# A change to a kernel

A Trainium2 kernel in raw Bass. Each change is traced through the code before it is run; then its result is given, and at the end why.

## The inputs

From the reference program:

~~~python
D_MODEL = 1024
BATCH = 1
SEQ = 512
DEPTH = 1
ROPE_THETA = 10000.0
EPS = 1e-6
Q_BLOCK = 128
MLA_HEADS = 4
MLA_Q_RANK = 256
MLA_KV_RANK = 256
MLA_NOPE_DIM = 128
MLA_ROPE_DIM = 64
MLA_V_DIM = 128
DIFF_HEADS = 4
DIFF_QK_DIM = 64
DIFF_V_DIM = 2 * DIFF_QK_DIM
MIX_WIDTH = MLA_HEADS * MLA_V_DIM + DIFF_HEADS * DIFF_V_DIM
IN_SPLITS = (MLA_Q_RANK, MLA_KV_RANK, MLA_ROPE_DIM,
             DIFF_HEADS * 2 * DIFF_QK_DIM, DIFF_HEADS * 2 * DIFF_QK_DIM, DIFF_HEADS * DIFF_V_DIM)
IN_COLS = sum(IN_SPLITS)
N_GROUPS = 4
EXPERTS_PER_GROUP = 8
N_EXPERTS = N_GROUPS * EXPERTS_PER_GROUP
TOP_K = 2
D_EXPERT = 512
MOE_BLOCK = 128
MEM_LEN = 256
HEAD_DIM = 64
N_HEADS = D_MODEL // HEAD_DIM
N_KV_GROUPS = 4
HEADS_PER_GROUP = N_HEADS // N_KV_GROUPS
CMP_BLOCK = 32
CMP_STRIDE = 16
SEL_BLOCK = 64
SEL_TOP_N = 16
WINDOW = 512
SEL_Q_CHUNK = 16
CONV_CH = D_MODEL
CONV_WIDTH = 31
X_HEADS = 4
X_HEAD_DIM = D_MODEL // X_HEADS
D_FF = int(math.ceil(8 * D_MODEL / 3 / 256)) * 256
def setup_inputs(seed=0):
    out = dict(first_inputs(seed))
    for name, value in second_inputs(seed + 1).items():
        if name != "x":
            out[name + "_2"] = value
    return out
def setup_inputs(seed=0):
    import zlib
    import numpy as np
    out = dict(_drawn_inputs(seed))
    spreads = {}
    factors = {'norm1_g': 8.0,
     'q_a_norm_g': 8.0,
     'kv_a_norm_g': 8.0,
     'lambda_q1': 8.0,
     'lambda_q2': 3.873,
     'subln_g': 8.0,
     'norm2_g': 3.931,
     'b_router_group': 6.704,
     'b_router_expert': 7.667,
     'norm_mix_g_2': 6.523,
     'conv_dw_b_2': 12.44,
     'conv_ln_g_2': 23.568,
     'conv_ln_b_2': 22.421,
     'cmp_pos_2': 3.44,
     'norm_x_g_2': 182.685,
     'norm_ffn_g_2': 11.589,
     'final_norm_g_2': 22.832}
    for name, (base, spread) in spreads.items():
        noise = np.random.default_rng([zlib.crc32(name.encode()), seed]).standard_normal(out[name].shape)
        drawn = base * np.exp(spread * noise) if base else spread * noise
        out[name] = __import__('jax').numpy.asarray(drawn.astype(out[name].dtype))
    for name, factor in factors.items():
        out[name] = (out[name] * factor).astype(out[name].dtype)
    return out
~~~

## The kernel

This version passes the check below. Parts that the changes do not touch are left out, as marked.

~~~python
from contextlib import ExitStack
import concourse.bass as bass
from concourse import mybir
F32 = mybir.dt.float32
F32R = mybir.dt.float32r
I32 = mybir.dt.int32
ALU = mybir.AluOpType
ACT = mybir.ActivationFunctionType
AX = mybir.AxisListType.X
P = 128
S = 512
TT = S // P
D = 1024
KT = D // P
EPS = 1e-6
C = 512
SLOT = KT * C
N_DENSE_SLOTS = 4
N_SLOTS = 6
MLA_SCALE = (128 + 64) ** -0.5
# ... lines 21 to 25 left out
CAP = 64
# ... lines 27 to 33 left out
NH = 16
NCMP = 32
D_FF = 2816
FT = D_FF // P
NG = 1040
MEM = 256
K1_ID, K1_MASK, K1_N = 0, 128, 256
K2_COS, K2_SIN, K2_LT, K2_IOTA, K2_TOK, K2_ANTI, K2_N = 0, 128, 384, 512, 640, 644, 772
V_N1, V_N2, V_MIX, V_XN, V_FFN, V_QA, V_KVA, V_SUB, V_DWB, V_LNG, V_LNB, V_C = (
    0, 8, 16, 24, 32, 40, 42, 44, 45, 53, 61, 69)
V_DW, V_POS, V_W2 = 77, 77 + KT * CONV_W, 77 + KT * CONV_W + 32
V_BA = V_W2 + 128
V_N = V_BA + 32
# ... lines 47 to 49 left out
FIRST = {}
CHUNK_LAST = []
CHUNK_DMAS = []
def plan(stage, engines, chunks=0, dmas=1):
    FIRST[stage] = len(GROUPS)
    GROUPS.extend(engines)
    per = len(engines) // chunks if chunks else 0
# ... lines 57 to 63 stand in the diff
plan("kpe", ["dve"] * 4, 1)
plan("dq", ["dve"] * 4, 1)
plan("ada2", ["dve"] * 2, 2)
plan("dk", ["dve"] * 4, 1)
# ... lines 68 to 74 stand in the diff
plan("router", ["dve"])
plan("rank", ["dve"])
# ... lines 77 to 81 left out
for _n in range(2):
# ... lines 83 to 104 left out
plan("ffin", ["act", "act", "dve", "dve"] * (FT // 2), FT // 2, 2)
FFOUT = [4, 4, 4, 4, 4, 2]
# ... lines 107 to 118 stand in the diff
    return 16 * sum(CHUNK_DMAS[i] for i in range(c + 1) if slot_of(i) == slot_of(c))
HALVES = []
FIRST_HALF = {}
at = B1_CHUNKS - 2
used = 0
for _stage, _n, _cols in (("wo", 2, 2048), ("xv", 2, 2048), ("glu_g0", 1, 2048), ("glu_a0", 1, 2048), ("glu_g1", 1, 2048),
                          ("glu_a1", 1, 2048), ("q2", 2, 2048), ("kvc", 1, 2048), ("kk", 1, 2048),
                          ("vv", 1, 2048), ("ga0", 1, 2048), ("ga1", 1, 2048), ("gc0", 1, 2048), ("gc1", 1, 2048), ("pw", 2, 2048), ("wo2", 2, 2048), ("xk", 1, 2048),
                          ("xq", 2, 2048), ("xo", 2, 2048), ("ffin", FT // 2, 2048)):
# ... lines 128 to 140 left out
for _n, _k in enumerate(FFOUT):
    for _half in range(_k // 2):
        used += 1
        HALVES.append((at + _n, _half, 2048, "ff_used", used))
# ... lines 145 to 156 stand in the diff
    return t if t < 16 else 16 + 2 * (t - 16)
def unit_of(n):
# ... lines 159 to 173 left out
def build(nc, io):
    ctx = ExitStack()
    with ctx:
        def sb(name, shape, dt=F32):
# ... lines 178 to 180 left out
        def dram(name, shape, dt=F32):
            return nc.dram_tensor(name, shape, dt, kind="Internal").ap()
        with ExitStack() as names:
# ... lines 184 to 190 stand in the diff
        late = sb("late", [P, 1024])
        k1 = sb("k1", [P, K1_N])
        cols = sb("cols", [P, V_N])
        ones = sb("ones", [P, P])
# ... lines 195 to 200 left out
        small = sb("small", [P, 320])
        banks = [ctx.enter_context(nc.psum_tensor(f"bank{i}", [P, C], F32)) for i in range(8)]
        def slot(i):
            return slots[:, i * SLOT:(i + 1) * SLOT]
        def A(off, n, *dims):
            v = area[:, off:off + n]
            return v.rearrange("p (a b) -> p a b", a=dims[0]) if dims else v
        def E(off, n, *dims):
            v = slots[:, 4 * SLOT + off:4 * SLOT + off + n]
            return v.rearrange("p (a b) -> p a b", a=dims[0]) if dims else v
        def AR(off, n, *dims):
            piece, at = (area0_r, 0) if off < 4096 else (area1_r, 4096) if off < 8432 else (area2_r, 8432)
            v = piece[:, off - at:off - at + n]
            return v.rearrange("p (a b) -> p a b", a=dims[0]) if dims else v
# ... lines 215 to 224 left out
        ID = k1[:, K1_ID:K1_ID + P]
# ... lines 226 to 234 left out
        hT = A(0, 4096, KT)
# ... lines 236 to 239 left out
        CTN = A(10240, 2048, TT)
        KPE = A(12288, C)
# ... lines 242 to 257 stand in the diff
        PB_MORE = A(18944, 2048, 4)
        def prob_tile(n):
            return PB[:, n % 4, :] if n < 16 or n % 8 < 4 else PB_MORE[:, n % 4, :]
        B1, A1, B2, A2 = (small[:, i * 8:i * 8 + 8] for i in range(4))
        ssq = small[:, 32:48]
        rstd = small[:, 48:64]
        csil = small[:, 64:72]
# ... lines 265 to 283 left out
        XG = A(0, 2048, 2)
        XT = [A(2048, 1024, KT), A(3072, 1024, KT)]
        SG = A(4096, 1024, 2)
        AA = A(5120, 1024, 2)
# ... lines 288 to 301 left out
        BROW = A(15400, NG)
# ... lines 303 to 357 left out
        half_ssq, last_bias, last_std, last_rstd = (small[:, 224:232], small[:, 232:236], small[:, 236:240],
                                                    small[:, 240:244])
        g_dram = dram("bias_falling", [NH, NG])
        h2_dram = dram("h2_rows", [S, D])
# ... lines 362 to 368 stand in the diff
                 "scores_full", "exp_done", "max_ready", "rcp_ready", "scaled",
                 "probs_mla", "probs_diff", "pt_full", "pt_ready", "pv_full", "pv_emptied",
                 "sub_squares", "sub_full", "sub_var", "sub_std", "sub_ready", "x_ready", "out_done"] + MORE_SEMS
        s = {n: sem(n) for n in names}
        w_loaded = [s[f"w_loaded{i}"] for i in range(N_DENSE_SLOTS)]
        xpose_emptied = [s["bank6_emptied"], s["bank7_emptied"]]
        tiles_emptied = [s[f"tiles_emptied{i}"] for i in range(N_TILE_BANKS)]
        def split_bank(n):
# ... lines 377 to 384 stand in the diff
        block = ctx.enter_context(nc.Block())
# ... lines 386 to 396 left out
        ADA_PARTS = [[0, 1, 2, 3], [4, 5], [6, 7], [8, 9], [10, 11]]
        GLU_AT = (21, 23, 24, 26)
        CHUNK_NO = {}
        at = 0
        for name, n in (("ada0", 4), ("c", 1), ("ada1", 2), ("kpe", 1), ("dq", 1), ("ada2", 2), ("dk", 1), ("ada3", 2),
# ... lines 402 to 407 left out
            at += n
        @block.sync
# ... lines 410 to 417 stand in the diff
                    sp.wait_ge(s["proj_done"], CHUNK_LAST[prev] + 1)
                i = slot_of(c)
                for off, src in loads:
                    k, n = src.shape[1], src.shape[2]
# ... lines 422 to 457 stand in the diff
            sp.dma_start(MTOK_KEYS, io["mem_2"][0].rearrange("(t p) d -> p t d", p=P)).then_inc(s["mem_loaded"], 16)
            sp.wait_ge(s["pt_full"], 32)
            sp.dma_start(slot(5).rearrange("p (k n) -> p k n", k=KT), xkv[:, :, 0:C]).then_inc(s["router_loaded"], 16)
# ... lines 461 to 464 left out
            def expert_weight(i, w, e, loaded):
                k, n = w.shape[2], w.shape[3]
                sp.dma_start((slot(i) if isinstance(i, int) else i).rearrange("p (a k n) -> p a k n", a=1, k=k),
                             w[:, bass.ds(e, 1), :, :]).then_inc(loaded, 16)
# ... lines 469 to 594 left out
        def _(pe):
            def bank_of(g):
                if g >= 4:
                    engine = GROUPS[g - 4]
                    pe.wait_ge(emptied_sem[engine], emptied(engine, g - 4))
                return banks[g % 4]
# ... lines 601 to 603 left out
            def loaded(c):
                pe.wait_ge(w_loaded[slot_of(c)], loaded_value(c))
                return slot(slot_of(c))
# ... lines 607 to 661 left out
            def transposes(n, pieces):
                if n >= 2:
                    pe.wait_ge(xpose_emptied[n % 2], n // 2)
                for c0, src in pieces:
                    rows = src.shape[1]
                    last = nc.tensor.transpose(banks[6 + n % 2][0:rows, c0:c0 + P], src, ID)
                last.then_inc(s["xpose_full"], 1)
            def split_transposes(n, pieces):
                before_it = n - XP["mem_early"] - N_TILE_BANKS
# ... lines 671 to 674 left out
                last.then_inc(s["xpose_full"], 1)
# ... lines 676 to 678 left out
            def split_norm_transposes(stage, XN):
                pe.wait_ge(s["xn_ready"], TT * (NORM_NO[stage] + 1))
                for c in range(KT):
                    split_transposes(XP[stage] + c, [(t * P, XN[:, t, c * P:(c + 1) * P]) for t in range(TT)])
            def transpose_tokens(stage, XT, n_tiles, width=P, c_first=0):
                for c in range(n_tiles):
                    transposes(XP[stage] + c, [(t * P, XT[:, t, c * width:(c + 1) * width]) for t in range(TT)])
            def transposed_emptied(n):
                pe.wait_ge(xpose_emptied[0], (n + 1) // 2)
                pe.wait_ge(xpose_emptied[1], n // 2)
            def norm_transposes(n, XN):
                pe.wait_ge(s["xn_ready"], TT * (NORM_NO[n] + 1))
                transpose_tokens(n, XN, KT)
                transposed_emptied(XP[n] + KT)
            def keep_busy(bank, n):
                for _ in range(n):
                    nc.tensor.matmul(bank[:, :], ones[:, :], gate2[:, 0:C], start=True, stop=True)
# ... lines 696 to 717 stand in the diff
                width = C if n < 2 else NG - 2 * C
# ... lines 719 to 758 stand in the diff
            transpose_tokens("latents", Z, 4)
            token_major("dq", hT, C, CHUNK_NO["dq"])
            pe.wait_ge(s["rope_ready"], TT)
# ... lines 762 to 764 left out
            pe.wait_ge(s["rope_ready"], 2 * TT)
# ... lines 766 to 769 left out
            pe.wait_ge(s["rope_ready"], 3 * TT)
# ... lines 771 to 787 left out
            for h in range(4):
                accumulate(bank_of(g)[:, :], [(wkv[:, k, h, 0:P], CTN[:, 2 + k, :]) for k in range(2)]
# ... lines 790 to 796 stand in the diff
                           ).then_inc(s["proj_done"], 1)
                g += 1
# ... lines 799 to 810 stand in the diff
                        n, a = 16 + 2 * (t - 16) + half, 64 * half
# ... lines 812 to 820 left out
                           ).then_inc(s["pv_full"], 1)
# ... lines 822 to 830 stand in the diff
            scores(2)
# ... lines 832 to 955 left out
            def moe_transpose_x(p, it, b):
# ... lines 957 to 959 left out
                rows = XG[:, b, :].rearrange("q (p k) -> q k p", k=KT)
# ... lines 961 to 1301 left out
            def ffn_out(f, t, half, w):
                tokens, out_cols = slice(t * P, (t + 1) * P), slice(half * C, (half + 1) * C)
# ... lines 1304 to 1323 left out
        def _(act):
            steps = [0]
            def then(ins):
                steps[0] += 1
                ins.then_inc(s["act_step"], 1)
                act.wait_ge(s["act_step"], steps[0])
            def full(g):
                act.wait_ge(s["proj_done"], g + 1)
                return banks[g % 4]
            def empty(ins):
                ins.then_inc(s["act_emptied"], 1)
# ... lines 1335 to 1340 left out
            def transposed(n):
                act.wait_ge(s["xpose_full"], n + 1)
                return banks[6 + n % 2]
# ... lines 1344 to 1359 left out
            def norm(XN, ready=None, first=1, ahead_of_root=None):
                k = norms[0]
                norms[0] += 1
                for t in range(TT):
                    if t == TT - 1 and ahead_of_root is not None:
                        ahead_of_root()
                    if ready is not None:
                        act.wait_ge(ready, first + t)
                    nc.scalar.activation(XN[:, t, :], X[:, t, :], ACT.Square, accum_out=ssq[:, t:t + 1]
                                         ).then_inc(s["ssq_ready"], 1)
                act.wait_ge(s["var_ready"], TT * k + TT)
                nc.scalar.activation(std4, var4, ACT.Sqrt).then_inc(s["std_ready"], TT)
            norms = [0]
            def norm_columns(stage, hT, scale, bias):
                for c in range(0, KT, 2):
                    n = XP[stage] + c
                    act.wait_ge(s["xpose_full"], n + 1)
                    nc.scalar.activation(hT[:, c, :], norm2_bank(c)[:, :], ACT.Identity, bias=bias[:, c:c + 1],
                                         scale=scale[:, c:c + 1]).then_inc(xpose_emptied[n % 2], 1)
            def split_weights(upto_half):
                while highs[0] < upto_half:
# ... lines 1381 to 1386 left out
                    if half == 0:
                        act.wait_ge(w_loaded[slot_of(c)], loaded_value(c))
# ... lines 1389 to 1391 left out
            def split_columns(stage, scale):
                for c in range(KT):
                    nc.scalar.activation(hTS[0][:, c, :], split_transposed(XP[stage] + c)[:, :], ACT.Copy,
                                         scale=scale[:, c:c + 1]).then_inc(s["x_high"], 1)
            def ada(part):
                for n, j in enumerate(ADA_PARTS[part]):
                    bank = full(FIRST[f"ada{part}"] + n)
                    empty(nc.scalar.activation(GATE_ROWS[j], bank[:, :], ACT.Copy))
            act.wait_ge(s["onehot_loaded"], 32)
# ... lines 1401 to 1415 stand in the diff
                for half in range(2):
                    piece = slice(256 * half, 256 * half + 256)
# ... lines 1418 to 1420 left out
            act.wait_ge(s["asked_of_act"], ASKED["latents"])
            nc.scalar.activation(stdc, varc, ACT.Sqrt).then_inc(s["given_by_act"], 1)
            ada(1)
            for c in range(4):
                n = XP["latents"] + c
                nc.scalar.activation(CTN[:, c, :], transposed(n)[:, :], ACT.Copy, scale=col(V_QA, c)
                                     ).then_inc(xpose_emptied[n % 2], 1)
# ... lines 1428 to 1430 left out
            for c in range(4):
                n = XP["dq"] + c
                nc.scalar.activation(DQ[:, c, :], transposed(n)[:, :], ACT.Copy, scale=DIFF_SCALE
                                     ).then_inc(xpose_emptied[n % 2], 1)
            act.wait_ge(s["asked_of_act"], ASKED["lam"])
            nc.scalar.activation(lamv[:, 2:4], lamv[:, 0:2], ACT.Exp).then_inc(s["given_by_act"], 1)
            act.wait_ge(s["bias_stored"], 16)
            for c in range(4):
                n = XP["dk"] + c
                nc.scalar.activation(DK[:, c, :], transposed(n)[:, :], ACT.Copy).then_inc(xpose_emptied[n % 2], 1)
            for t in range(TT):
                empty(nc.scalar.activation(DV[:, t, :], full(FIRST["dv"] + t)[:, :], ACT.Copy))
# ... lines 1443 to 1455 stand in the diff
            def wo_high_piece(t):
                m, q = t // 4, t % 4
                if q == 0:
                    act.wait_ge(w_loaded[slot_of(CHUNK_NO["wo"] + m)], loaded_value(CHUNK_NO["wo"] + m))
                piece = slice(q * C, (q + 1) * C)
# ... lines 1461 to 1552 left out
            def moe_high_y(p):
                at_least(act, s["rows_full"], 8 * p)
                for half in range(2):
                    act.wait_ge(s["y_ready"], 2 * p + 1 + half)
                    piece = slice(half * C, (half + 1) * C)
# ... lines 1558 to 1781 left out
            norm_by_tile(XN4, s["dve_emptied"], emptied("dve", FIRST["xo"] + 4))
# ... lines 1783 to 1814 left out
        def _(dve):
            steps = [0]
            def then(ins):
                steps[0] += 1
                ins.then_inc(s["dve_step"], 1)
                dve.wait_ge(s["dve_step"], steps[0])
            def full(g):
                dve.wait_ge(s["proj_done"], g + 1)
                return banks[g % 4]
# ... lines 1824 to 1833 left out
            def norm(XN):
                k = norms[0]
                norms[0] += 1
                dve.wait_ge(s["ssq_ready"], TT * (k + 1))
                nc.vector.tensor_scalar(var4, ssq[:, 0:TT], 1.0 / D, EPS, ALU.mult, ALU.add
                                        ).then_inc(s["var_ready"], TT)
                dve.wait_ge(s["std_ready"], TT * k + TT)
                then(nc.vector.reciprocal(rstd[:, 0:TT], std4))
                for t in range(TT):
                    nc.vector.tensor_scalar(XN[:, t, :], X[:, t, :], rstd[:, t:t + 1], None, ALU.mult
                                            ).then_inc(s["xn_ready"], 1)
            def norm_columns(stage, hT, scale, bias):
                for c in range(1, KT, 2):
                    n = XP[stage] + c
                    dve.wait_ge(s["xpose_full"], n + 1)
                    nc.vector.tensor_scalar(hT[:, c, :], norm2_bank(c)[:, :], scale[:, c:c + 1], bias[:, c:c + 1],
                                            ALU.mult, ALU.add).then_inc(xpose_emptied[n % 2], 1)
            def split_columns(stage, scale):
                for c in range(KT):
# ... lines 1853 to 1855 left out
                    nc.vector.scalar_tensor_tensor(hTS[1][:, c, :], banks[4 + split_bank(n)][:, :], scale[:, c:c + 1],
# ... lines 1857 to 1875 stand in the diff
                        ins = nc.vector.scalar_tensor_tensor(acc, w[:, k, :], csil[:, k:k + 1], acc, ALU.mult, ALU.add)
                    else:
                        ins = nc.vector.tensor_scalar(acc, w[:, k, :], csil[:, k:k + 1], None, ALU.mult)
                    steps[0] += 1
                    ins.then_inc(s["dve_step"], 1)
                    if k == 3 and at_k3 is not None:
                        at_k3()
                dve.wait_ge(s["dve_step"], steps[0])
                nc.vector.tensor_tensor(ada_acc[:, b, :], ada_acc[:, b, :], ada_acc[:, b + 1, :], ALU.add
# ... lines 1885 to 1891 stand in the diff
                bank = full(g)
                x3 = bank[:, 0:n].rearrange("p (h b) -> p h b", b=32)
                o3 = out.rearrange("p (h b) -> p h b", b=32)
                cos = bass.AP(late, K2_COS + t * 32, [[1024, P], [0, 2 * heads], [1, 32]])
                nc.vector.tensor_tensor(o3, x3, cos, ALU.mult)
                swapped = bass.AP(bank, 32, [[C, P], [64, heads], [-32, 2], [1, 32]])
                sin = bass.AP(late, K2_SIN + t * 64, [[1024, P], [0, heads], [32, 2], [1, 32]])
                r4 = RT[:, 0:n].rearrange("p (h a b) -> p h a b", a=2, b=32)
                if ropes[0]:
                    dve.wait_ge(s["rope_ready"], ropes[0])
                ropes[0] += 1
# ... lines 1903 to 1948 stand in the diff
                nc.vector.tensor_tensor_reduce(out=lamin[:, 128 * i:128 * i + 64], in0=lamin[:, 128 * i:128 * i + 64],
                                               in1=lamin[:, 128 * i + 64:128 * i + 128], scale=1.0, scalar=0.0,
                                               op0=ALU.mult, op1=ALU.add, accum_out=lamv[:, i:i + 1]
                                               ).then_inc(s["asked_of_act"], 1)
            dve.wait_ge(s["act_emptied"], emptied("act", FIRST["c"] + 3))
            nc.vector.tensor_scalar(varc, ssq[:, 4:12], 1.0 / 256, EPS, ALU.mult, ALU.add).then_inc(s["asked_of_act"], 1)
            dve.wait_ge(s["given_by_act"], GIVEN["latents"])
            then(nc.vector.reciprocal(rstd[:, 4:12], stdc))
            for t in range(TT):
                for half in range(2):
                    piece = slice(256 * half, 256 * half + 256)
# ... lines 1960 to 1971 left out
            dve.wait_ge(s["xpose_full"], XP["kpe"] + 1)
# ... lines 1973 to 1976 left out
            dve.wait_ge(s["dve_emptied"], emptied("dve", ADA_GROUP[9]))
            nc.vector.scalar_tensor_tensor(A2, A2, 1.0, cols[:, V_N2:V_N2 + KT], ALU.add, ALU.mult)
            ada(4)
            dve.wait_ge(s["given_by_act"], GIVEN["lam"])
# ... lines 1981 to 1987 stand in the diff
                    i = n % 8
# ... lines 1989 to 2026 left out
            def residual(stage, gate, XN=None):
                for n in range(8):
                    g = FIRST[stage] + n
                    half, t = n // 4, n % 4
                    piece = slice(half * C, half * C + C)
# ... lines 2032 to 2110 left out
            nc.vector.tensor_reduce(RS(RANK, 8), R3(800, [32, 8], [1, 32]), AX, ALU.add).then_inc(s["dve_emptied"], 1)
# ... lines 2112 to 2134 left out
            nc.vector.tensor_copy(RS(1184, 64), over[:, 0:64]).then_inc(s["dve_emptied"], 1)
# ... lines 2136 to 2151 left out
            nc.vector.tensor_scalar(idx[:, :], bank[:, 0:N_BLOCKS], float(NO_TOKEN), None, ALU.add).then_inc(s["dve_emptied"], 1)
# ... lines 2153 to 2166 left out
            nc.vector.tensor_copy(slot_weight[:, :], bank[:, 0:N_BLOCKS]).then_inc(s["dve_emptied"], 1)
# ... lines 2168 to 2270 left out
            for c in range(0, KT, 2):
                if c == 0 or c == 4:
                    dve.wait_ge(s["dve_emptied"], emptied("dve", FIRST[f"glu_a{c // 4}"] + 3))
                for j in range(CONV_W):
                    if c == 0 and j in GLU_AT:
                        gate_glu(4 + GLU_AT.index(j))
                    for u in (c, c + 1):
                        tap = col(V_DW, u * CONV_W + j)
                        acc = banks[4 + u % 4][:, :]
                        if j:
                            dve.wait_ge(s["dve_step"], steps[0] - 1)
                            ins = nc.vector.scalar_tensor_tensor(acc if j < CONV_W - 1 else CV[:, u, :],
# ... lines 2283 to 2294 left out
            for c in range(KT):
                ins = nc.vector.tensor_tensor(CV[:, c, :], CV[:, c, :], bank[:, :], ALU.subtract)
# ... lines 2297 to 2332 left out
                nc.vector.tensor_tensor(GC[:, c, :], full(g)[:, :], GC[:, c, :], ALU.mult).then_inc(s["dve_emptied"], 1)
# ... lines 2334 to 2439 left out
        def _(pool):
# ... lines 2441 to 2446 left out
            def wo_low_piece(t):
# ... lines 2448 to 2453 left out
                ins = nc.gpsimd.tensor_tensor(low_half(m)[:, piece], raw_half(m)[:, piece], high_half(m)[:, piece],
# ... lines 2455 to 2622 left out
~~~

## The check

Each version is built for the chip and then run in the instruction-level simulator with its race detector on. The run must end, and the outputs must be finite and agree with the reference within bounds. A version can fail by a data race, a semaphore race, a deadlock, NaN or inf, wrong values, a read of memory that it has not written, or a refusal by the build. The simulator fills memory that was never written with NaN and refuses most reads of bytes that still belong to an earlier tile.

## Change 1, to the kernel above

~~~diff
--- before.py
+++ after.py
@@ -57,7 +57,7 @@
     for c in range(chunks):
         CHUNK_LAST.append(FIRST[stage] + per * (c + 1) - 1)
         CHUNK_DMAS.append(dmas)
-plan("toep", ["dve"] * 3)
+plan("toep", ["act"] * 3)
 plan("modcols", ["dve"] * 4, 4)
 plan("c", ["act"] * 4, 1)
 plan("ada1", ["act"] * 2, 2)
@@ -68,7 +68,7 @@
 plan("ada3", ["dve"] * 2, 2)
 plan("dv", ["act"] * 4, 1)
 plan("ada4", ["act"] * 2, 2)
-plan("up", ["dve"] * 4 + ["act"] * 12, 1, 2)
+plan("up", ["dve"] * 12 + ["act"] * 4, 1, 2)
 plan("wo", ["dve"] * 8, 2)
 B1_CHUNKS = len(CHUNK_LAST)
 plan("router_raw", ["dve"])
@@ -107,12 +107,8 @@
 def emptied(engine, g):
     return sum(e == engine for e in GROUPS[:g + 1])
 CHUNK_DMAS += [1] * len(FFOUT)
-ADA_ORDER = (0, 2, 1, 3, 4, 5, 6, 7, 8, 9, 10, 11)
-ADA_PLACE = {j: n for n, j in enumerate(ADA_ORDER)}
-FIRST_SLOTS = (0, 1, 3, 0, 2, 1, 3, 0, 1, 3, 2, 0, 3, 2, 2, 3, 1, 1)
-ADA_CHUNK = {0: 0, 2: 1, 1: 2, 3: 3, 4: 5, 5: 6, 6: 9, 7: 10, 8: 12, 9: 13, 10: 15, 11: 16}
 def slot_of(c):
-    return FIRST_SLOTS[c] if c < B1_CHUNKS - 2 else (c - B1_CHUNKS) % 2
+    return c % N_DENSE_SLOTS if c < B1_CHUNKS - 2 else (c - B1_CHUNKS) % 2
 def before(c):
     return max([i for i in range(c) if slot_of(i) == slot_of(c)], default=-1)
 def loaded_value(c):
@@ -145,12 +141,12 @@
 XP = {}
 N_TILE_BANKS = 4
 at = 0
-for _stage, _n in (("norm1", KT), ("latents", 4), ("kpe", 1), ("dq", 4), ("dk", 4), ("qpe", 2), ("mem0", KT // 2), ("norm2", KT),
+for _stage, _n in (("norm1", KT), ("latents", 4), ("kpe", 1), ("dq", 4), ("dk", 4), ("qpe", 4), ("mem0", KT // 2), ("norm2", KT),
                    ("h2_rows", KT),                   ("mem_early", KT), ("mix", KT), ("mem", KT), ("normx", KT), ("ffn", KT)):
     XP[_stage] = at
     at += _n
 NORM_NO = {"norm1": 0, "norm2": 1, "mix": 2, "normx": 3, "ffn": 4}
-ADA_GROUP = [FIRST["modcols"] + ADA_PLACE[j] for j in range(4)] + [FIRST[f"ada{(j - 2) // 2}"] + j % 2 for j in range(4, 12)]
+ADA_GROUP = [FIRST["modcols"] + j for j in range(4)] + [FIRST[f"ada{(j - 2) // 2}"] + j % 2 for j in range(4, 12)]
 ASKED = {"lam": 2, "latents": 3, "router_group": 4, "router_expert": 5, "layer_norm": 6}
 GIVEN = {"csil": 1, "latents": 2, "lam": 3, "router_group": 4, "router_expert": 5, "layer_norm": 6}
 def first_score(t):
@@ -184,7 +180,7 @@
             low_r, high_r, xl_r, lent_r, area0_r, area1_r, area2_r = (
                 names.enter_context(nc.sbuf_tensor(name, [P, n], F32R)) for name, n in (
                     ("low_r", 2 * SLOT), ("high_r", SLOT), ("xl_r", SLOT), ("lent_r", 2 * SLOT),
-                    ("area0_r", 4096), ("area1_r", 8432 - 4096), ("area2_r", FT * C)))
+                    ("area0_r", 4096), ("area1_r", 8432 - 4096), ("area2_r", 22016 - 8432)))
         slots = sb("slots", [P, N_SLOTS * SLOT])
         area = sb("area", [P, 22016])
         X = sb("X", [P, TT, D])
@@ -242,16 +238,16 @@
         DQ = A(12800, 2048, 4)
         DK = A(14848, 2048, 4)
         Z = A(16896, 2048, TT)
-        QN = A(16896, 2048, 4)
+        QNS = (AR(16896, 2048, 4), AR(5120, 2048, 4))
         RQ = A(18944, 2048, TT)
-        KN = A(18944, 2048, 4)
+        KNS = (AR(18944, 2048, 4), AR(2048, 2048, 4))
         RT = A(20992, C)
-        QPE = A(20992, 1024, 2)
+        QPS = xl_r[:, 2048:4096].rearrange("p (h n) -> p h n", h=4)
+        KPS = (AR(20992, C), AR(21504, C))
         BADA = E(4096, 2048, 4)
         ada_acc = E(2048, 2048, 4)
-        SQUARES1 = A(8192, 4096, TT)
-        DIAG1 = E(0, 512, TT)
-        QRT = E(0, 1024, TT)
+        XN1 = E(4096, 4096, TT)
+        QRT = E(0, 2048, TT)
         PT = [E(0, 2048, TT), E(2048, 2048, TT)]
         PB = E(4096, 2048, 4)
         VM = E(6144, 2048, TT)
@@ -362,7 +358,7 @@
         xv_dram = dram("context_values", [P, 2048])
         xk_dram = dram("context_keys", [P, 1024])
         names = ["w_loaded0", "w_loaded1", "w_loaded2", "w_loaded3", "cols_loaded", "x_loaded", "consts",
-                 "proj_done", "act_emptied", "dve_emptied", "ones_set", "ada_acc", "norm1_ready", "c_half",
+                 "proj_done", "act_emptied", "dve_emptied", "ones_set", "ada_acc", "norm1_ready", "up_high",
                  "act_step", "dve_step", "asked_of_act", "given_by_act",
                  "ssq_ready", "var_ready", "std_ready", "xn_ready", "xpose_full", "bank6_emptied", "bank7_emptied",
                  "latents_ready", "rope_ready",
@@ -377,8 +373,6 @@
             return (n - XP["mem_early"]) % N_TILE_BANKS
         def wo_bank(g):
             return 4 + (g - FIRST["wo"]) % TT if g >= FIRST["wo"] + TT else g % 4
-        def columns_bank(j):
-            return banks[2 + ADA_PLACE[j]] if j in (1, 3) else None
         def norm2_bank(c):
             return banks[(6, 7, (FIRST["router_raw"] + 2) % 4, (FIRST["router_raw"] + 3) % 4)[c % 4]]
         emptied_sem = {"act": s["act_emptied"], "dve": s["dve_emptied"]}
@@ -410,8 +404,8 @@
         def _(sp):
             def chunk(c, loads):
                 prev = before(c)
-                if prev in ADA_CHUNK.values():
-                    sp.wait_ge(s["ada_acc"], [ADA_CHUNK[j] for j in ADA_ORDER].index(prev) + 1)
+                if 0 <= prev < 4:
+                    sp.wait_ge(s["ada_acc"], prev + 1)
                 elif prev >= len(CHUNK_LAST):
                     sp.wait_ge(s["ff_used"], 2 * (prev - len(CHUNK_LAST) + 1))
                 elif prev >= 0 and not B1_CHUNKS <= c < B1_CHUNKS + 2:
@@ -422,36 +416,34 @@
                     dst = slot(i)[:, off:off + k * n].rearrange("p (k n) -> p k n", k=k)
                     sp.dma_start(dst, src).then_inc(w_loaded[slot_of(c)], 16)
             w_ada, w_in, w_out = io["w_ada"], w3(io["w_in"][0]), w3(io["w_out"][0])
-            def ada(*chunks):
-                for j in chunks:
-                    chunk(ADA_CHUNK[j], [(0, w_ada[:, j, :, :])])
-            def c_rows(half, loaded):
-                sp.dma_start(slot(slot_of(CHUNK_NO["c"]))[:, half * 2048:half * 2048 + 2048]
-                             .rearrange("p (k n) -> p k n", k=4), w_in[:, 4 * half:4 * half + 4, 0:512]).then_inc(loaded, 16)
+            def ada(part):
+                for n, j in enumerate(ADA_PARTS[part]):
+                    chunk(CHUNK_NO[f"ada{part}"] + n, [(0, w_ada[:, j, :, :])])
+            chunk(0, [(0, w_ada[:, 0, :, :])])
             sp.dma_start(X[:], io["x"][0].rearrange("(t p) d -> p t d", p=P)).then_inc(s["x_loaded"], 16)
-            ada(0, 2)
-            c_rows(0, s["c_half"])
-            ada(1)
-            sp.wait_ge(s["ada_acc"], ADA_PLACE[0] + 1)
-            sp.dma_start(slot(0)[:, 0:2048].rearrange("p (k n) -> p k n", k=4), w_ada[:, 3, 0:4, :]
+            chunk(1, [(0, w_ada[:, 1, :, :])])
+            chunk(2, [(0, w_ada[:, 2, :, :])])
+            sp.dma_start(slot(3)[:, 0:2048].rearrange("p (k n) -> p k n", k=4), w_ada[:, 3, 0:4, :]
                          ).then_inc(s["ada_half"], 16)
-            chunk(ADA_CHUNK[3], [(2048, w_ada[:, 3, 4:8, :])])
-            c_rows(1, w_loaded[slot_of(CHUNK_NO["c"])])
+            chunk(3, [(2048, w_ada[:, 3, 4:8, :])])
+            chunk(CHUNK_NO["c"], [(0, w_in[:, :, 0:512])])
             sp.dma_start(late[:, 0:K2_N], io["k2"]).then_inc(s["consts"], 16)
             sp.dma_start(lamin, io["lam"].partition_broadcast(P)).then_inc(s["consts"], 16)
+            sp.wait_ge(s["xpose_full"], KT)
             for n, first in enumerate((2048, 5120)):
                 sp.dma_start(BADA[:, 2 * n:2 * n + 2, :].rearrange("p a b -> p (a b)"),
                              io["b_ada"][0, first:first + D].partition_broadcast(P)).then_inc(s["consts"], 16)
-            ada(4, 5)
+            ada(1)
             chunk(CHUNK_NO["kpe"], [(0, w_in[:, :, 512:576])])
             chunk(CHUNK_NO["dq"], [(0, w_in[:, :, 576:1088])])
-            ada(6, 7)
+            ada(2)
             chunk(CHUNK_NO["dk"], [(0, w_in[:, :, 1088:1600])])
-            ada(8, 9, 11, 10)
+            ada(3)
             chunk(CHUNK_NO["dv"], [(0, w_in[:, :, 1600:2112])])
-            chunk(CHUNK_NO["wo"], [(0, w_out[:, :, 0:C])])
+            ada(4)
             chunk(CHUNK_NO["up"], [(0, w3(io["w_q_up"][0])), (2 * 768, w3(io["w_kv_up"][0]))])
-            chunk(CHUNK_NO["wo"] + 1, [(0, w_out[:, :, C:2 * C])])
+            for n in range(2):
+                chunk(CHUNK_NO["wo"] + n, [(0, w_out[:, :, n * C:(n + 1) * C])])
             w2, pw, wo2 = w3(io["w_in_2"][0]), w3(io["conv_pw_w_2"][0]), w3(io["w_out_2"][0])
             xq, xkv, xo = w3(io["xq_w_2"][0]), w3(io["xkv_w_2"][0]), w3(io["xo_w_2"][0])
             sp.wait_ge(s["exp_done"], 48)
@@ -696,22 +688,17 @@
             def ada(part):
                 for n, j in enumerate(ADA_PARTS[part]):
                     g = FIRST[f"ada{part}"] + n
-                    pe.wait_ge(s["ada_acc"], ADA_PLACE[j] + 1)
+                    pe.wait_ge(s["ada_acc"], j + 1)
                     accumulate(bank_of(g)[:, :], [(ones[:, :], ada_acc[:, 2 * (j % 2), :])]).then_inc(s["proj_done"], 1)
             def ada_columns(j):
-                pe.wait_ge(s["ada_acc"], ADA_PLACE[j] + 1)
-                bank = columns_bank(j) if columns_bank(j) is not None else bank_of(ADA_GROUP[j])
+                pe.wait_ge(s["ada_acc"], j + 1)
+                bank = bank_of(ADA_GROUP[j])
                 for n in range(4):
                     last = nc.tensor.matmul(bank[:, 64 * n:64 * n + 64],
-                                            ada_acc[:, 2 * (ADA_PLACE[j] % 2), n * P:(n + 1) * P], ones[:, 0:64],
-                                            start=True, stop=True)
+                                            ada_acc[:, 2 * (j % 2), n * P:(n + 1) * P], ones[:, 0:64], start=True, stop=True)
                 last.then_inc(s["proj_done"], 1)
-            def ones_products(n):
-                for _ in range(n):
-                    nc.tensor.matmul(banks[7][:, 0:P], ones[:, :], ones[:, :], start=True, stop=True)
+            pe.wait_ge(s["cols_loaded"], 32)
             pe.wait_ge(s["ones_set"], 1)
-            ones_products(36)
-            pe.wait_ge(s["cols_loaded"], 32)
             pe.wait_ge(s["onehot_loaded"], 32)
             pe.wait_ge(s["bias_rows_ready"], 1)
             for n in range(3):
@@ -719,40 +706,20 @@
                 g = FIRST["toep"] + n
                 accumulate(bank_of(g)[0:NH, 0:width], [(RB[0:33, :], OH[0:33, n * C:n * C + width])]
                            ).then_inc(s["proj_done"], 1)
-            ones_products(22)
-            pe.wait_ge(s["xn_ready"], TT)
-            for c in range(KT):
-                n = XP["norm1"] + c
-                if n >= 2:
-                    pe.wait_ge(xpose_emptied[n % 2], n // 2)
-                for t in range(TT):
-                    last = nc.tensor.matmul(banks[6 + n % 2][:, t * P:(t + 1) * P], X[:, t, c * P:(c + 1) * P], DIAG1[:, t, :],
-                                            start=True, stop=True)
-                last.then_inc(s["xpose_full"], 1)
             ada_columns(0)
-            ada_columns(2)
-            w = slot(slot_of(CHUNK_NO["c"])).rearrange("p (k n) -> p k n", k=KT)
-            def c_product(t, half):
-                bank = banks[(FIRST["c"] + t) % 4]
-                for k in range(4 * half, 4 * half + 4):
+            ada_columns(1)
+            norm_transposes("norm1", XN1)
+            for j in range(2, 4):
+                ada_columns(j)
+            w = loaded(CHUNK_NO["c"])[:, 0:SLOT].rearrange("p (k n) -> p k n", k=KT)
+            for t in range(TT):
+                bank = bank_of(FIRST["c"] + t)
+                for k in range(KT):
                     if t == 0:
                         pe.wait_ge(s["h_ready"], k + 1)
                     last = nc.tensor.matmul(bank[:, :], hT[:, k, t * P:(t + 1) * P], w[:, k, :], start=k == 0,
                                             stop=k == KT - 1)
-                if half:
-                    last.then_inc(s["proj_done"], 1)
-            pe.wait_ge(s["c_half"], 16)
-            pe.wait_ge(s["dve_emptied"], emptied("dve", ADA_GROUP[2]))
-            c_product(0, 0)
-            c_product(1, 0)
-            ada_columns(1)
-            c_product(2, 0)
-            c_product(3, 0)
-            ada_columns(3)
-            loaded(CHUNK_NO["c"])
-            for t in range(TT):
-                c_product(t, 1)
-            transposed_emptied(XP["norm1"] + KT)
+                last.then_inc(s["proj_done"], 1)
             ada(1)
             token_major("kpe", hT, 64, CHUNK_NO["kpe"])
             pe.wait_ge(s["latents_ready"], TT)
@@ -790,7 +757,7 @@
                            ).then_inc(s["proj_done"], 1)
                 g += 1
             pe.wait_ge(s["rope_ready"], 4 * TT)
-            transpose_tokens("qpe", QRT, 2)
+            transpose_tokens("qpe", QRT, 4)
             for t in range(TT):
                 accumulate(bank_of(g)[:, :].rearrange("p (h n) -> p h n", h=4),
                            [(CTN[:, 2 + k, t * P:(t + 1) * P], wkv[:, k, :, P:2 * P]) for k in range(2)]
@@ -799,12 +766,13 @@
             def scores(t):
                 h, i = t // TT % 4, t % TT
                 if t < 16:
-                    n, a = t, 64 * (h % 2)
+                    n, tokens = t, slice(i * P, (i + 1) * P)
                     if n >= 4:
                         pe.wait_ge(s["exp_done"], n - 3)
                     accumulate(banks[SCORE_BANK[n % 4]][:, :],
-                               [(QN[:, h, i * P:(i + 1) * P], KN[:, h, :]),
-                                (QPE[a:a + 64, h // 2, i * P:(i + 1) * P], KPE[a:a + 64, :])]
+                               [(QNS[0][:, h, tokens], KNS[0][:, h, :]), (QNS[0][:, h, tokens], KNS[1][:, h, :]),
+                                (QNS[1][:, h, tokens], KNS[0][:, h, :]),
+                                (QPS[:, h, tokens], KPS[0]), (QPS[:, h, tokens], KPS[1])]
                                ).then_inc(s["scores_full"], 1)
                 else:
                     for half in range(2):
@@ -822,9 +790,8 @@
             def sub_sums(h):
                 pe.wait_ge(s["sub_squares"], h + 1)
                 accumulate(banks[4 + h][:, :], [(ones[:, :], SUBS[:, h, :])]).then_inc(s["sub_full"], 1)
-            pe.wait_ge(s["act_emptied"], emptied("act", FIRST["up"] + 11))
-            pe.wait_ge(xpose_emptied[0], (XP["qpe"] + 3) // 2)
-            pe.wait_ge(xpose_emptied[1], (XP["qpe"] + 2) // 2)
+            pe.wait_ge(s["dve_emptied"], emptied("dve", FIRST["up"] + 11))
+            transposed_emptied(XP["qpe"] + 4)
             scores(0)
             scores(1)
             all_emptied(g)
@@ -1401,15 +1368,19 @@
             act.wait_ge(s["pads_set"], 1)
             nc.scalar.activation(RB[0:32, :], RB[0:32, :], ACT.Copy, scale=8.0).then_inc(s["bias_rows_ready"], 1)
             act.wait_ge(s["x_loaded"], 16)
-            norm(SQUARES1)
+            norm(XN1)
+            for n in range(3):
+                width = C if n < 2 else NG - 2 * C
+                bank = full(FIRST["toep"] + n)
+                empty(nc.scalar.activation(BROW[0:NH, n * C:n * C + width], bank[0:NH, 0:width], ACT.Copy))
+            act.wait_ge(s["act_emptied"], emptied("act", FIRST["toep"] + 2))
+            act.dma_start(g_dram, BROW[0:NH, :]).then_inc(s["bias_stored"], 16)
             act.wait_ge(s["norm1_ready"], 1)
             for t in range(TT):
-                nc.scalar.activation(DIAG1[:, t, :], ID, ACT.Copy, scale=rstd[:, t:t + 1]).then_inc(s["xn_ready"], 1)
+                nc.scalar.activation(XN1[:, t, :], X[:, t, :], ACT.Copy, scale=rstd[:, t:t + 1]).then_inc(s["xn_ready"], 1)
             for c in range(KT):
                 n = XP["norm1"] + c
                 nc.scalar.activation(hT[:, c, :], transposed(n)[:, :], ACT.Copy).then_inc(xpose_emptied[n % 2], 1)
-            act.wait_ge(s["dve_emptied"], emptied("dve", FIRST["toep"] + 2))
-            act.dma_start(g_dram, BROW[0:NH, :]).then_inc(s["bias_stored"], 16)
             for t in range(TT):
                 bank = full(FIRST["c"] + t)
                 nc.scalar.activation(Z[:, t, :], bank[:, :], ACT.Copy)
@@ -1443,13 +1414,15 @@
             ada(4)
             g = FIRST["up"]
             for h in range(4):
-                empty(nc.scalar.activation(QN[:, h, :], full(g + 4 + h)[:, :], ACT.Copy, scale=MLA_SCALE))
+                nc.scalar.activation(QNS[0][:, h, :], full(g + 4 + h)[:, :], ACT.Copy, scale=MLA_SCALE
+                                     ).then_inc(s["up_high"], 1)
             for h in range(4):
-                empty(nc.scalar.activation(KN[:, h, :], full(g + 8 + h)[:, :], ACT.Copy))
-            for c in range(2):
-                n = XP["qpe"] + c
-                nc.scalar.activation(QPE[:, c, :], transposed(n)[:, :], ACT.Copy, scale=MLA_SCALE
-                                     ).then_inc(xpose_emptied[n % 2], 1)
+                nc.scalar.activation(KNS[0][:, h, :], full(g + 8 + h)[:, :], ACT.Copy).then_inc(s["up_high"], 1)
+            act.wait_ge(s["rope_ready"], 4 * TT)
+            nc.scalar.activation(KPS[0], KPE, ACT.Copy).then_inc(s["up_high"], 1)
+            for h in range(4):
+                nc.scalar.activation(QPS[:, h, :], transposed(XP["qpe"] + h)[:, :], ACT.Copy, scale=MLA_SCALE
+                                     ).then_inc(s["up_high"], 1)
             act.wait_ge(s["mod_biased"], 4)
             for t in range(TT):
                 empty(nc.scalar.activation(VM[:, t, :], full(g + 12 + t)[:, :], ACT.Copy))
@@ -1857,19 +1830,18 @@
                                                    hTS[0][:, c, :], ALU.mult, ALU.subtract
                                                    ).then_inc(tiles_emptied[split_bank(n)], 1)
             highs = [0]
-            def ada_part(j, at_k3=None):
-                c, place = ADA_CHUNK[j], ADA_PLACE[j]
-                w = slot(slot_of(c)).rearrange("p (k n) -> p k n", k=KT)
+            def ada_part(c, j, at_k3=None):
+                w = slot(c % N_DENSE_SLOTS).rearrange("p (k n) -> p k n", k=KT)
                 if j == 3:
                     dve.wait_ge(s["ada_half"], 16)
                 else:
-                    dve.wait_ge(w_loaded[slot_of(c)], loaded_value(c))
-                if place >= 2:
-                    dve.wait_ge(s["proj_done"], ADA_GROUP[ADA_ORDER[place - 2]] + 1)
-                b = 2 * (place % 2)
+                    dve.wait_ge(w_loaded[c % N_DENSE_SLOTS], loaded_value(c))
+                if j >= 2:
+                    dve.wait_ge(s["proj_done"], ADA_GROUP[j - 2] + 1)
+                b = 2 * (j % 2)
                 for k in range(KT):
                     if j == 3 and k == 4:
-                        dve.wait_ge(w_loaded[slot_of(c)], loaded_value(c))
+                        dve.wait_ge(w_loaded[c % N_DENSE_SLOTS], loaded_value(c))
                     acc = ada_acc[:, b + k % 2, :]
                     if k >= 2:
                         dve.wait_ge(s["dve_step"], steps[0] - 1)
@@ -1885,7 +1857,7 @@
                                         ).then_inc(s["ada_acc"], 1)
             def ada(part):
                 for n, j in enumerate(ADA_PARTS[part]):
-                    ada_part(j)
+                    ada_part(CHUNK_NO[f"ada{part}"] + n, j)
             ropes = [0]
             def rope(g, t, heads, out):
                 n = heads * 64
@@ -1903,46 +1875,52 @@
                 nc.vector.tensor_tensor(r4, swapped, sin, ALU.mult).then_inc(s["dve_emptied"], 1)
                 dve.wait_ge(s["dve_emptied"], emptied("dve", g))
                 nc.vector.tensor_tensor(out, out, RT[:, 0:n], ALU.add).then_inc(s["rope_ready"], 1)
+            def rope_twice(g, t, out):
+                bank = full(g)
+                cosines, sines = RT[:, 256:512], RT[:, 0:256]
+                dve.wait_ge(s["rope_ready"], ropes[0])
+                ropes[0] += 1
+                nc.vector.tensor_tensor(cosines.rearrange("p (h b) -> p h b", b=32),
+                                        bank[:, 0:256].rearrange("p (h b) -> p h b", b=32),
+                                        bass.AP(late, K2_COS + t * 32, [[1024, P], [0, 8], [1, 32]]), ALU.mult)
+                nc.vector.tensor_tensor(sines.rearrange("p (h a b) -> p h a b", a=2, b=32),
+                                        bass.AP(bank, 32, [[C, P], [64, 4], [-32, 2], [1, 32]]),
+                                        bass.AP(late, K2_SIN + t * 64, [[1024, P], [0, 4], [32, 2], [1, 32]]), ALU.mult
+                                        ).then_inc(s["dve_emptied"], 1)
+                dve.wait_ge(s["dve_emptied"], emptied("dve", g))
+                nc.vector.tensor_tensor(out.rearrange("p (h a b) -> p h a b", h=4, a=2),
+                                        bass.AP(area, 20992 + 256, [[22016, P], [64, 4], [0, 2], [1, 64]]),
+                                        bass.AP(area, 20992, [[22016, P], [64, 4], [0, 2], [1, 64]]), ALU.add
+                                        ).then_inc(s["rope_ready"], 1)
             nc.vector.memset(ones_d[:], 1.0 / D)
             nc.vector.memset(small[:, 152:153], 0.0)
             nc.vector.memset(ones[:], 1.0).then_inc(s["ones_set"], 1)
-            def keep_columns(j):
-                columns = full(ADA_GROUP[j])
-                if columns_bank(j) is not None:
-                    columns = columns_bank(j)
-                at = 4 * j if j < 4 else 16 + 4 * (j - 6)
-                nc.vector.tensor_tensor(small[:, at:at + 4],
-                                        columns[:, 0:256].rearrange("p (n c) -> p n c", c=64)[:, :, 0:1]
-                                        .rearrange("p n c -> p (n c)"),
-                                        cols[:, V_BA + at:V_BA + at + 4], ALU.add).then_inc(s["dve_emptied"], 1)
-            for n in range(3):
-                width = C if n < 2 else NG - 2 * C
-                bank = full(FIRST["toep"] + n)
-                nc.vector.tensor_copy(BROW[0:NH, n * C:n * C + width], bank[0:NH, 0:width]).then_inc(s["dve_emptied"], 1)
+            dve.wait_ge(s["given_by_act"], GIVEN["csil"])
+            ada_part(0, 0)
             norms[0] += 1
             dve.wait_ge(s["ssq_ready"], TT)
             nc.vector.tensor_scalar(var4, ssq[:, 0:TT], 1.0 / D, EPS, ALU.mult, ALU.add).then_inc(s["var_ready"], TT)
             def first_rstd():
                 dve.wait_ge(s["std_ready"], TT)
                 nc.vector.reciprocal(rstd[:, 0:TT], std4).then_inc(s["norm1_ready"], 1)
-            def modulate(half):
-                piece = slice(4 * half, 4 * half + 4)
-                keep_columns(half)
-                keep_columns(2 + half)
-                dve.wait_ge(s["dve_emptied"], emptied("dve", ADA_GROUP[2 + half]))
-                then(nc.vector.scalar_tensor_tensor(A1[:, piece], A1[:, piece], 1.0, cols[:, V_N1 + 4 * half:V_N1 + 4 * half + 4],
-                                                    ALU.add, ALU.mult))
-                for c in range(4 * half, 4 * half + 4):
-                    dve.wait_ge(xpose_emptied[c % 2], c // 2 + 1)
-                    nc.vector.tensor_scalar(hT[:, c, :], hT[:, c, :], A1[:, c:c + 1], B1[:, c:c + 1], ALU.mult, ALU.add
-                                            ).then_inc(s["h_ready"], 1)
-            dve.wait_ge(s["given_by_act"], GIVEN["csil"])
-            ada_part(0, first_rstd)
-            ada_part(2)
-            modulate(0)
-            ada_part(1)
-            ada_part(3)
-            modulate(1)
+            ada_part(1, 1, first_rstd)
+            ada_part(2, 2)
+            ada_part(3, 3)
+            def keep_columns(j):
+                at = 4 * j if j < 4 else 16 + 4 * (j - 6)
+                nc.vector.tensor_tensor(small[:, at:at + 4],
+                                        full(ADA_GROUP[j])[:, 0:256].rearrange("p (n c) -> p n c", c=64)[:, :, 0:1]
+                                        .rearrange("p n c -> p (n c)"),
+                                        cols[:, V_BA + at:V_BA + at + 4], ALU.add).then_inc(s["dve_emptied"], 1)
+            for j in range(4):
+                keep_columns(j)
+            dve.wait_ge(s["dve_emptied"], emptied("dve", FIRST["modcols"] + 3))
+            then(nc.vector.scalar_tensor_tensor(A1, A1, 1.0, cols[:, V_N1:V_N1 + KT], ALU.add, ALU.mult))
+            dve.wait_ge(xpose_emptied[0], KT // 2)
+            dve.wait_ge(xpose_emptied[1], KT // 2)
+            for c in range(KT):
+                nc.vector.tensor_scalar(hT[:, c, :], hT[:, c, :], A1[:, c:c + 1], B1[:, c:c + 1], ALU.mult, ALU.add
+                                        ).then_inc(s["h_ready"], 1)
             ada(1)
             dve.wait_ge(s["consts"], 64)
             for i in range(2):
@@ -1981,7 +1959,19 @@
             then(nc.vector.tensor_tensor(lamv[:, 4:5], lamv[:, 3:4], lamv[:, 2:3], ALU.subtract))
             then(nc.vector.tensor_scalar(lamv[:, 5:6], lamv[:, 4:5], -LAMBDA_INIT, None, ALU.add))
             for t in range(TT):
-                rope(FIRST["up"] + t, t, 4, QRT[:, t, :])
+                rope_twice(FIRST["up"] + t, t, QRT[:, t, :])
+            for h in range(8):
+                out, factor = (QNS, MLA_SCALE) if h < 4 else (KNS, 1.0)
+                dve.wait_ge(s["up_high"], h + 1)
+                nc.vector.scalar_tensor_tensor(out[1][:, h % 4, :], full(FIRST["up"] + 4 + h)[:, :], factor,
+                                               out[0][:, h % 4, :], ALU.mult, ALU.subtract).then_inc(s["dve_emptied"], 1)
+            dve.wait_ge(s["up_high"], 9)
+            nc.vector.tensor_tensor(KPS[1], KPE, KPS[0], ALU.subtract)
+            for h in range(4):
+                n = XP["qpe"] + h
+                dve.wait_ge(s["up_high"], 10 + h)
+                nc.vector.scalar_tensor_tensor(QPS[64:128, h, :], banks[6 + n % 2][64:128, :], MLA_SCALE, QPS[64:128, h, :],
+                                               ALU.mult, ALU.subtract).then_inc(xpose_emptied[n % 2], 1)
             def inverse_sums(t):
                 for n in range(first_score(t), first_score(t + 1)):
                     dve.wait_ge(s["exp_done"], n + 1)
~~~

### Trace

1. Hunks in order.
- Plans: `toep` groups move to act; `up` becomes 12 dve and 4 act. The `ADA_*` tables go; `slot_of` is `c % 4` for early chunks.
- The count for `"qpe"` in the `XP` loop goes from 2 to 4; `ADA_GROUP` becomes plain order.
- `area2_r` grows to 13584 columns. `QNS`, `KNS`, `QPS`, `KPS`, `XN1` and a wider `QRT` replace the old views.
- Semaphore `c_half` becomes `up_high`.
- SP: loads in chunk order, and an `xpose_full` wait before BADA.
- PE: `norm_transposes` replaces the diagonal products; c is one pass; `scores` has five products per MLA tile.
- ACT: copies toep, scales XN1, writes high parts.
- DVE: `ada_part(c, j)`, `rope_twice`, low parts.

2. Aliasing. The F32R names are 8192+4096+4096+8192 = 24576 = 6*4096 columns, matching `slots`. The area pieces are 4096+4336+13584 = 22016, matching `area`. Thus `xl_r` is slot 3. `AR(16896)`, `AR(18944)`, `AR(20992)` and `AR(21504, 512)` lie in `area2_r`, the last ending at 22016. `AR(5120, 2048)` ends at 7168, inside `area1_r`; `AR(2048, 2048)` ends at 4096. No view overruns its piece, and the added names do not exceed the 22016 columns of `area`.

3. Chunks. The numbers are ada0 0-3, c 4, ada1 5-6, kpe 7, dq 8, ada2 9-10, dk 11, ada3 12-13, dv 14, ada4 15-16, up 17, wo 18-19. Chunk 4 reuses slot 0 and waits `ada_acc` 1; its loaded value is 32. Chunk 5 waits `ada_acc` 2, chunk 7 waits 4. Chunk 9 (slot 1, prev 5) waits `proj_done` of ada1's first group; PE's sum follows the DVE reads through `ada_acc`. Chunk 15 takes slot 3 after dk (11). Chunk 18 takes slot 0 after chunk 16; chunk 19 takes slot 1 after up. SP's order equals the numbering, so each `loaded_value` is exact.

4. Can the start deadlock? toep is groups 0-2, modcols 3-6, c 7-10. PE issues toep after `bias_rows_ready`, which ACT gives before `norm(XN1)`. DVE now waits `GIVEN["csil"]` before it produces `var_ready`. If ACT gave csil only after norm, that would be a cycle. The printed ACT sequence from `act.wait_ge(s["pads_set"], 1)` to the c copies holds no csil increment, and in the old order `ada_part(0)` already had to finish before `modulate`, hT and c. So csil cannot sit at or beyond the left-out lines in the c copies, and precedes norm. Its exact line is left out.

5. First trips: DVE `ada_part(0,0)` gives `ada_acc` 1, then `var_ready`; ACT gives `std_ready`; `first_rstd` inside part 1 gives `norm1_ready`. ACT copies toep as `proj_done` reaches 1, 2, 3 and stores BROW after `act_emptied` 3. PE group 3 needs no bank wait; group 4 needs `act_emptied` 1; groups 5 and 6 need 2 and 3. DVE part 2 needs `proj_done` 4, part 3 needs 5. All are supplied without a later DVE step. c's groups 7-10 wait dve 1-4, from `keep_columns(0..3)`, which precede the hT update. No cycle.

6. XN1 is slot 5; BADA lies on its first half. ACT writes squares, then X*rstd; PE reads after `xn_ready` 4. SP loads BADA after `sp.wait_ge(s["xpose_full"], KT)`, when the eighth batch is done. DVE updates hT only after both `xpose_emptied` reach 4, i.e. after all eight ACT copies. BROW (15400..16440) is held until ACT's `bias_stored` wait ahead of DK. These orders hold.

7. `rope_twice`. `ropes[0]` runs 12..15, so each trip waits for the previous add to finish reading RT. cosines use RT columns 256..511, sines 0..255; the sum waits on `dve_emptied` from the later product, and DVE is a strict FIFO. The add reads offsets 21248 and 20992 with dims 4, 2 (step 0), 64 = 512 and writes QRT's 512 columns: each head twice. QRT is E(0..2048), `ada_acc` starts at E(2048), so they do not meet. The total rope count is 4*4 = 16, ACT's target.

8. `up` is groups 35-50. PE needs banks of 39-42 emptied by ropes, 43-46 by q low parts, 47-50 by k low parts. For h=0 ACT writes `QNS[0]` and `up_high` 1; DVE then reads the same PSUM bank, so the two do not collide. At h=7 it is `up_high` 8. DVE needs nothing from later PE work. Each `scalar_tensor_tensor` has one PSUM input, within the rule the Trainium skill's PSUM page gives for VectorE.

9. Does `KPS[0]` overwrite RT in use? It covers 20992..21503. ACT writes after `rope_ready` 16, the last reader's own increment. That closes it. KPE was filled by ACT before these ropes; the fill lines are left out, but the old scores read KPE at both a=0 and a=64, so both halves exist. `KPS[1]` follows `up_high` 9.

10. qpe transposes. XP start is 8+4+1+4+4 = 21, so n = 21..24. n=23 waits `xpose_emptied[1]` 11, given by DVE for n=21 after ACT's `up_high` 10. ACT writes all 128 partitions of QPS; DVE overwrites 64..127 with the low part after that increment, operands all starting at partition 64. `transposed_emptied(25)` asks 13 and 12: even n through 24 count 13, odd count 12. Later stages shift by 2, so bank parity is kept; norm2 starts at 29, odd as 27 was.

11. Old tenants. `KNS[1]` lies on hT: DVE writes it after up products that follow every hT product on PE. `KNS[0]` lies on RQ and `QNS[0]` on Z, consumed earlier by transposes in PE order. QPS is slot 3's second half, last read by DVE for chunk 15, before the ropes. `QNS[1]` at 5120..7168 and later writers of slot 3 during attention depend on left-out declarations; printed lines show no conflict.

12. Before `scores(0)` PE waits dve up+11 and both bank counts. Those DVE increments follow `up_high` 8 through 13 and, in FIFO order, the `KPS[1]` write, so all operands are ordered. The products are (qh)(kh+kl)+(ql)kh and, with stacked halves, the full rope term: `QPS` has [high; low] against duplicated keys. Only low*low of the nope part is lost. All operands are F32R on both sides.

13. Weighing: counts, slots and values agree throughout. The riskiest new access is QPS with ACT and DVE sharing a bank, closed by `dve.wait_ge(s["up_high"], 10 + h)`. The residual risk is a hidden tenant of area 5120..7168 or of slot 3. The forecast is a pass.

Verdict before the run: it passes the check (chance of passing: 80 in 100).

### Result

The version passed the check. It also gave the right result on a Trainium2 chip.

## Why change 1 passed

A near version was refused by the build:

~~~text
AssertionError: matmul: the stationary operand (lhsT) lowers to [[24576, 128], [0, 2], [1, 64]], which must be a [K, M] pattern with exactly one free dimension (got 3 dims including the partition dim); slice or rearrange lhsT so its free dims merge (the compiler back end: "RHS AP can only have one free dimension")
  line 2595, in kernel: build(nc, io)
  line 586, in build: @block.tensor
  line 761, in _: transposes(XP["qpe"] + h, [(t * P, bass.AP(slots, 4 * SLOT + 256 * t + 64 * h,
  line 659, in transposes: last = nc.tensor.transpose(banks[6 + n % 2][0:rows, c0:c0 + P], src, ID)
~~~

From that version to this one:

~~~diff
--- before.py
+++ after.py
@@ -248,5 +248,5 @@
         ada_acc = E(2048, 2048, 4)
         XN1 = E(4096, 4096, TT)
-        QRT = E(0, 1024, TT)
+        QRT = E(0, 2048, TT)
         PT = [E(0, 2048, TT), E(2048, 2048, TT)]
         PB = E(4096, 2048, 4)
@@ -656,5 +656,5 @@
                     pe.wait_ge(xpose_emptied[n % 2], n // 2)
                 for c0, src in pieces:
-                    rows = src.shape[1] if len(src.shape) == 2 else src.shape[1] * src.shape[2]
+                    rows = src.shape[1]
                     last = nc.tensor.transpose(banks[6 + n % 2][0:rows, c0:c0 + P], src, ID)
                 last.then_inc(s["xpose_full"], 1)
@@ -758,7 +758,5 @@
                 g += 1
             pe.wait_ge(s["rope_ready"], 4 * TT)
-            for h in range(4):
-                transposes(XP["qpe"] + h, [(t * P, bass.AP(slots, 4 * SLOT + 256 * t + 64 * h,
-                                                           [[N_SLOTS * SLOT, P], [0, 2], [1, 64]])) for t in range(TT)])
+            transpose_tokens("qpe", QRT, 4)
             for t in range(TT):
                 accumulate(bank_of(g)[:, :].rearrange("p (h n) -> p h n", h=4),
@@ -1878,4 +1876,21 @@
                 dve.wait_ge(s["dve_emptied"], emptied("dve", g))
                 nc.vector.tensor_tensor(out, out, RT[:, 0:n], ALU.add).then_inc(s["rope_ready"], 1)
+            def rope_twice(g, t, out):
+                bank = full(g)
+                cosines, sines = RT[:, 256:512], RT[:, 0:256]
+                dve.wait_ge(s["rope_ready"], ropes[0])
+                ropes[0] += 1
+                nc.vector.tensor_tensor(cosines.rearrange("p (h b) -> p h b", b=32),
+                                        bank[:, 0:256].rearrange("p (h b) -> p h b", b=32),
+                                        bass.AP(late, K2_COS + t * 32, [[1024, P], [0, 8], [1, 32]]), ALU.mult)
+                nc.vector.tensor_tensor(sines.rearrange("p (h a b) -> p h a b", a=2, b=32),
+                                        bass.AP(bank, 32, [[C, P], [64, 4], [-32, 2], [1, 32]]),
+                                        bass.AP(late, K2_SIN + t * 64, [[1024, P], [0, 4], [32, 2], [1, 32]]), ALU.mult
+                                        ).then_inc(s["dve_emptied"], 1)
+                dve.wait_ge(s["dve_emptied"], emptied("dve", g))
+                nc.vector.tensor_tensor(out.rearrange("p (h a b) -> p h a b", h=4, a=2),
+                                        bass.AP(area, 20992 + 256, [[22016, P], [64, 4], [0, 2], [1, 64]]),
+                                        bass.AP(area, 20992, [[22016, P], [64, 4], [0, 2], [1, 64]]), ALU.add
+                                        ).then_inc(s["rope_ready"], 1)
             nc.vector.memset(ones_d[:], 1.0 / D)
             nc.vector.memset(small[:, 152:153], 0.0)
@@ -1945,5 +1960,5 @@
             then(nc.vector.tensor_scalar(lamv[:, 5:6], lamv[:, 4:5], -LAMBDA_INIT, None, ALU.add))
             for t in range(TT):
-                rope(FIRST["up"] + t, t, 4, QRT[:, t, :])
+                rope_twice(FIRST["up"] + t, t, QRT[:, t, :])
             for h in range(8):
                 out, factor = (QNS, MLA_SCALE) if h < 4 else (KNS, 1.0)
~~~

The most fragile point is how PE gets a rope query twice, in partitions 0–63 and 64–127, so that `QPS` can hold a high part above and a low part below. `transpose_tokens("qpe", QRT, 4)` keeps it right: its piece `XT[:, t, c * width:(c + 1) * width]`, with `width=P`, is 128 adjacent columns, so the stationary operand has one free dimension.

That works because `rope_twice` has already written each head twice. Its add reads `area` through `[0, 2]` and fills 4·2·64 = 512 columns of `QRT`, which is `E(0, 2048, TT)`.

The near version kept `QRT` at 1024 columns and asked PE for the repeat: `[[N_SLOTS * SLOT, P], [0, 2], [1, 64]]`. The builder lowered it to `[[24576, 128], [0, 2], [1, 64]]` and refused it: the stationary operand must have "exactly one free dimension". A step of 0 over 2 cannot merge with a step of 1 over 64. This rule comes from the message. The repeat itself was not refused on VectorE: the passing add uses it as an input.

The near version stopped at the build, so nothing past that is known of it (not run).

The high and low split is then ordered by `dve.wait_ge(s["up_high"], 10 + h)` ahead of DVE's write of `QPS[64:128, h, :]`.

The trace in hindsight. The forecast was right. Steps 7 and 10 decided it: 512 duplicated columns per token tile, transposes n = 21 to 24, waits of 13 and 12, and `up_high` reaching 4+4+1+4 = 13. Step 12 carries them into `scores`.



One gap: step 7 sees "each head twice" but never tests the transpose's stationary operand for its free dimensions, which is where the near version was refused.

Step 4 places the csil increment by elimination, since its line is left out; the elimination is sound. Steps 9 and 11 rest on left-out lines for KPE's fill and for tenants of area 5120..7168 and slot 3. The pass settles these doubts for the simulator, and the right result on the chip agrees.

To carry over. When a matmul or transpose operand is changed to repeat data, check that the stationary operand still has exactly one free dimension; if it does not, one cure, as here, is to write the duplicate out in memory first, with the buffer enlarged to hold it.
